# A change to a kernel

A Trainium2 kernel in Tile. Each change is traced through the code before it is run; then its result is given, and at the end why.

## The inputs

From the reference program:

~~~python
D_MODEL = 1024
BATCH = 1
SEQ = 1024
DEPTH = 1
MEM_LEN = 256
POOL_WIDTH = 512
POOL_GROUPS = 4
POOL_GROUP_DIM = POOL_WIDTH // POOL_GROUPS
POOL_WINDOWS = (2, 4, 8, 16)
MEM_HEADS = 4
MEM_HEAD_DIM = 128
MEM_WIDTH = MEM_HEADS * MEM_HEAD_DIM
RWKV_HEAD_DIM = 64
RWKV_WIDTH = D_MODEL
RWKV_HEADS = RWKV_WIDTH // RWKV_HEAD_DIM
DECAY_LORA = 64
ICLR_LORA = 64
VRES_LORA = 32
GATE_LORA = 128
RWKV_COLS = 3 * RWKV_WIDTH + DECAY_LORA + ICLR_LORA + GATE_LORA
N_BRANCH = 3
OFF_Q = POOL_WIDTH
OFF_RWKV = OFF_Q + MEM_WIDTH
OFF_GATE = OFF_RWKV + RWKV_COLS
IN_COLS = OFF_GATE + N_BRANCH * D_MODEL
D_FF = 2816
CONV_WIDTH = 3
NORM_EPS = 1e-6
LNX_EPS = 64e-5
L2_EPS = 1e-12
kernel_name = "hybrid_pool_rwkv7_memxattn_convffn"
~~~

The reference program's inputs, by name, type and shape:

~~~text
x: float32 [1, 1024, 1024]
mem: float32 [1, 256, 1024]
mem_norm: float32 [1024]
norm_mix_pre: float32 [1, 1024]
norm_mix_post: float32 [1, 1024]
w_in: float32 [1, 1024, 7424]
mu_shift: float32 [1, 3328]
pool_w: float32 [1, 4, 128, 128]
pool_b: float32 [1, 512]
pool_scale: float32 [1, 512]
w_proj_pool: float32 [1, 512, 1024]
w_mem_kv: float32 [1, 1024, 1024]
w_proj_mem: float32 [1, 512, 1024]
w0: float32 [1, 1024]
w_up_decay: float32 [1, 64, 1024]
a0: float32 [1, 1024]
w_up_a: float32 [1, 64, 1024]
w_up_g: float32 [1, 128, 1024]
k_k: float32 [1, 1024]
k_a: float32 [1, 1024]
r_k: float32 [1, 16, 64]
ln_x_w: float32 [1, 1024]
ln_x_b: float32 [1, 1024]
v0: float32 [0, 1024]
w_down_v: float32 [0, 1024, 32]
w_up_v: float32 [0, 32, 1024]
w_proj_rwkv: float32 [1, 1024, 1024]
gate_b: float32 [1, 3, 1024]
w_o: float32 [1, 1024, 1024]
norm_ffn_pre: float32 [1, 1024]
norm_ffn_post: float32 [1, 1024]
w_ffn_up: float32 [1, 1024, 5632]
conv_w: float32 [1, 3, 5632]
conv_b: float32 [1, 5632]
w_ffn_down: float32 [1, 2816, 1024]
~~~

## The kernel

This version passes the check below. Parts that the changes do not touch are left out, as marked.

~~~python
import math
from functools import partial
from contextlib import ExitStack
import concourse.bass as bass
import concourse.tile as tile
from concourse import mybir
from concourse._compat import with_exitstack
F32 = mybir.dt.float32
FR = mybir.dt.float32r
AF = mybir.ActivationFunctionType
ALU = mybir.AluOpType
AX = mybir.AxisListType
# ... lines 13 to 15 left out
T = 1024
# ... lines 17 to 30 left out
for _n, _w in (("mem_norm", 8), ("g_mix_pre", 8), ("g_mix_post", 8), ("mu", 26), ("pool_b", 4),
               ("pool_scale", 4), ("w0", 8), ("a0", 8), ("k_k", 8), ("k_a", 8), ("r_k", 8),
# ... lines 33 to 38 left out
def trunk_kernel(ctx: ExitStack, tc: tile.TileContext, xT, memT, pvec, w_in, w_kv, w_upd, w_upg,
                 w_pool, w_ppool, w_pmem, w_prwkv, w_o, w_fup, w_fdn, out):
    nc = tc.nc
    V, A, G, PE, SP = nc.vector, nc.scalar, nc.gpsimd, nc.tensor, nc.sync
    const = ctx.enter_context(tc.tile_pool(name="const", bufs=1))
    wp = ctx.enter_context(tc.tile_pool(name="wp", bufs=1))
    psg = ctx.enter_context(tc.tile_pool(name="psg", bufs=2, space=PSUM))
    psk = ctx.enter_context(tc.tile_pool(name="psk", bufs=1, space=PSUM))
    pss = ctx.enter_context(tc.tile_pool(name="pss", bufs=2, space=PSUM))
# ... lines 48 to 66 left out
    def col(name, i):
        o, w = PV[name]
        return pv[:, o + i:o + i + 1]
# ... lines 70 to 73 left out
    G.affine_select(ident, ident, pattern=[[-1, P]], compare_op=ALU.is_equal, fill=0.0, base=0,
# ... lines 75 to 83 left out
    mstrict = const.tile([P, 64], F32, name="mstrict")
    mincl = const.tile([P, 64], F32, name="mincl")
    smask = const.tile([P, 512], F32, name="smask")
    G.memset(mstrict, 1.0)
    G.memset(mincl, 1.0)
    for lo in (0, 64):
        s = slice(lo, lo + 64)
        G.affine_select(mincl[s], mincl[s], pattern=[[1, 64]], compare_op=ALU.is_ge, fill=0.0,
                        base=0, channel_multiplier=-1)
        G.affine_select(mstrict[s], mstrict[s], pattern=[[1, 64]], compare_op=ALU.is_ge, fill=0.0,
# ... lines 94 to 109 left out
        return (lo_eng or V).tensor_tensor(lo, src, hi.bitcast(F32), op=ALU.subtract)
    hi_on_act, lo_on_dve, last_whi, hold = [False], [False], [None], [None]
    w_queue, whis, spare = [SP], [], [None]
    def split_w(src, hi, lo):
        if hi_on_act[0]:
            i = A.copy(hi, src)
            last_whi[0] = i.ins
            whis.append(i.ins)
            if hold[0] is not None:
                later(i, hold[0])
        else:
            G.tensor_scalar(hi, src, 1.0, 0.0, op0=ALU.mult, op1=ALU.add)
        (V if lo_on_dve[0] else G).tensor_tensor(lo, src, hi.bitcast(F32), op=ALU.subtract)
# ... lines 123 to 127 left out
    def load_w(ap, nk, kp=2, c=None):
        if c is None:
            cls[0] ^= 1
            c = cls[0]
        ps = Ws()
        ps.c = c
# ... lines 134 to 136 left out
    def load_more(ps, ap, k0, n, kp):
        if spare[0] is not None and ps.c == 1 and kp == 2 and k0 == 6:
# ... lines 139 to 144 left out
        if w_queue[0] is A:
            later(ld_, whis[-3])
# ... lines 147 to 149 left out
    last_mm = [None]
    def mm3(ps, w, x, start, stop):
# ... lines 152 to 154 left out
        PE.matmul(ps, wh, xl, start=False, stop=False)
        last_mm[0] = PE.matmul(ps, wl, xh, start=False, stop=stop).ins
        return first
    def gemm(ws, rhs, width=512, behind=None, ps=None, log=None, amid=None):
        if ps is None:
            ps = psg.tile([P, 512], F32, name="psg", tag=f"g{getattr(ws, 'c', 0)}")[:, :width]
        n = len(ws)
        for k in range(n):
            m = mm3(ps, ws[k], rhs(k), k == 0, k == n - 1)
            if k == 0 and behind is not None:
                later(m, behind)
            if log is not None:
                log.append(last_mm[0])
            if amid is not None and k == 3:
# ... lines 169 to 174 left out
    def table(name):
        load = A.preload_act_table_set(name).ins
# ... lines 177 to 179 left out
    def act(dst, src, func, **kw):
        i = A.activation(dst, src, func, **kw).ins
        tc.add_manual_dep(i, phase[0].name, nosync, reason="table")
        phase[1].append(i)
    def rstd(dst, ps, eps_col, scale=1.0):
        act(dst, ps, AF.Ln, bias=eps[:, eps_col:eps_col + 1], scale=scale)
        act(dst, dst, AF.Exp, scale=-0.5)
    def later(i, ins, plain=False):
        tc.add_manual_dep(i if plain else i.ins, ins.name, nosync, reason="order")
    table(LN_EXP)
    rw_ctx = ExitStack()
    rw = rw_ctx.enter_context(tc.tile_pool(name="rw", bufs=1))
# ... lines 192 to 211 left out
    def plain(t0, ws, sum_, amid=None):
        ts_ = slice(t0, t0 + 512)
        pj = [psg.tile([P, 512], F32, name="psg", tag=f"g{w.c}") for w in ws]
        for k in range(KC):
# ... lines 216 to 218 left out
            A.activation(hi, x, AF.Identity, scale=col("g_mix_pre", k))
            V.scalar_tensor_tensor(hl[:, k, ts_], x, col("g_mix_pre", k), hi.bitcast(F32), op0=ALU.mult,
# ... lines 221 to 229 left out
            if amid is not None and k == 3:
                amid()
        return pj
    def x_norm(t0, sum_):
        px = pss.tile([P, 512], F32, name="px", tag="s")
        later(PE.matmul(px, ones, sum_, start=True, stop=True), last_mm[0])
        rstd(xrs_[:, t0:t0 + 512], px, 0)
    late = [None]
    def normed(t0, behind=None, after=None):
        ts_ = slice(t0, t0 + 512)
        for k in range(KC):
            i = V.scalar_tensor_tensor(xr[k][:, ts_], xr[k][:, ts_], col("g_mix_pre", k), xrs_[:, ts_],
                                       op0=ALU.mult, op1=ALU.mult)
            if after is not None:
                later(i, after)
            hi = hh[:, k, ts_]
            i = A.copy(hi, xr[k][:, ts_])
            if behind:
                later(i, behind[2 * k + 1])
            V.tensor_tensor(hl[:, k, ts_], xr[k][:, ts_], hi.bitcast(F32), op=ALU.subtract)
    def scaled(ev, t0, ps):
        V.tensor_tensor(ps, ps, xrs_[:, t0:t0 + 512], op=ALU.mult)
        ev(t0, ps)
# ... lines 253 to 255 left out
        pss_ = [psg.tile([P, 512], F32, name="psg", tag=f"g{ws.c}") for ws in wss]
# ... lines 257 to 266 left out
    def shifted(m, dst):
        zc = wp.tile([P, 1], F32, name="zc", tag="zc", bufs=8)
        def evac(t0, ps):
# ... lines 270 to 273 left out
            else:
                V.scalar_tensor_tensor(d[:, 0:1], zc, col("mu", m), d[:, 0:1], op0=ALU.mult,
                                       op1=ALU.add)
            last_shift[0] = V.scalar_tensor_tensor(d[:, 1:512], ps[:, 0:511], col("mu", m), d[:, 1:512],
                                                   op0=ALU.mult, op1=ALU.add).ins
        return evac
    spills = []
    def spilled(dst, bias=None):
        def evac(t0, ps):
            st = wp.tile([P, 512], F32, name="st", tag="st", bufs=3)
            if bias is None:
                spills.append(A.copy(st, ps).ins)
# ... lines 286 to 290 left out
    lr = lr_ctx.enter_context(tc.tile_pool(name="lr", bufs=1, side="right"))
    ld = lr.tile([P, T], FR, name="ld", tag="ld")
    spare[0] = lr
    la = lr.tile([P, T], FR, name="la", tag="la")
    def up_tiles():
        return (wp.tile([P, 2, P], F32, name="uraw", tag="wraw0", bufs=3),
                wp.tile([P, 2, P], FR, name="uhi", tag="uhi", bufs=2),
                wp.tile([P, P], FR, name="ulo", tag="ulo", bufs=1))
# ... lines 299 to 314 left out
    def start():
        u = rw.tile([P, T], F32, name="lu", tag="X02")
        gl = rw.tile([P, 4, T], FR, name="gl", tag="AR")
# ... lines 318 to 322 left out
        def kv_done(n, t0):
            x_norm(t0, sums[:, n])
            for ev, ps in zip(evs, made[n]):
                scaled(ev, t0, ps)
# ... lines 327 to 336 left out
        def gate(t0):
            s = slice(t0, t0 + 512)
            act(gr[:, 0, s], gr[:, 0, s], AF.Sigmoid)
            gated.append(split(gr[:, 0, s], gl[:, 0, s], gl[:, 1, s]).ins)
        for t0, _ in HALVES:
            for n, (ev, ws) in enumerate(lo_):
                asked = partial(kv_done, 1, 512) if n == 0 and t0 == 0 else None
                scaled(ev, t0, gemm(ws, hrhs(t0), amid=asked))
                if asked:
                    table(SIGMOID)
                if n == 0:
                    gate(t0)
        for t0, _ in HALVES:
            for p in range(8):
                ps_ = slice(p * P, (p + 1) * P)
                ws = Ws([(gl[:, 2, ps_], gl[:, 3, ps_])])
                ws.c = 1
                spilled(d_g[p])(t0, gemm(ws, lambda k: (gl[:, 0, t0:t0 + 512], gl[:, 1, t0:t0 + 512])))
        normed(0, after=kv_first[0])
        normed(512, spills, gated[1])
        late[0] = spills[-1]
        act(u[0:64], u[0:64], AF.Tanh)
        later(phase[1][-1], spills[11], True)
        for q, o, l in ((slice(0, 64), slice(64, 128), ld), (slice(64, 128), slice(0, 64), la)):
            A.copy(l[q], u[q])
            V.tensor_tensor(l[o], u[q], l[q].bitcast(F32), op=ALU.subtract)
        return kv0
    def group_kv(g, kv):
        for i in range(len(kv), 2):
            p = 2 * g + i
            t = rw.tile([P, 2, T], F32, name=f"kv{i}", tag=f"X{i}{2 * g % 3}")
            in_block(16 + p, shifted(8 + p, t[:, 0]))
            in_block(24 + p, shifted(16 + p, t[:, 1]))
            kv.append(t)
        return kv
    Dc = const.tile([P, 8, NCH], F32, name="Dc")
    def square_sums(src, scale, sq, sp):
        for n, (t0, _) in enumerate(HALVES):
            s = slice(t0, t0 + 512)
            for d in (sp[:, 0, s], sq[:, s]):
                later(A.activation(d, src[:, s], AF.Square, scale=scale), late[0])
            V.tensor_tensor(sp[:, 1, s], sq[:, s], sp[:, 0, s].bitcast(F32), op=ALU.subtract)
        for n, (t0, _) in enumerate(HALVES):
            ps = pss.tile([P, 512], F32, name="phd", tag="s")
            PE.matmul(ps, bonesr, sp[:, 0, t0:t0 + 512], start=True, stop=False)
            PE.matmul(ps, bonesr, sp[:, 1, t0:t0 + 512], start=False, stop=True)
            yield slice(t0, t0 + 512), ps
    def rwkv_group(g, kv):
        tagA, tagB, tagC = ([f"X{i}{(2 * g + n) % 3}" for i in range(2)] for n in range(3))
        sp = rw.tile([P, 2, 2, T], FR, name="sp", tag="AR")
        tBN = [rw.tile([P, 2, T], F32, name=f"tBN{i}", tag=tagC[i]) for i in range(2)]
        tHV = rw.tile([P, 2, 2, T], F32, name="tHV", tag="HV")
        def c3(ap):
            return ap.rearrange("p (c s) -> p c s", s=C)
        BKs = [rw.tile([P, NCH, P], F32, name=f"BK{i}", tag=tagB[i]) for i in range(2)]
        def lengths():
            for i in range(2):
                for s, ps in square_sums(kv[i][:, 0], col("k_k", 2 * g + i), tHV[:, i, 1], sp[:, i]):
                    rstd(tHV[:, i, 1, s], ps, 1)
        if g:
            lengths()
            table(SIGMOID)
        for i in range(2):
            p = 2 * g + i
            uh, ul = load_up2(w_upd[p])
            for t0, _ in HALVES:
                s = slice(t0, t0 + 512)
                for e, l, dst, b in ((0, ld, tBN[i][:, 0, s], "w0"), (1, la, tHV[:, i, 0, s], "a0")):
                    ps = psg.tile([P, 512], F32, name="psu", tag="g0")
                    PE.matmul(ps, uh[:, e], l[:, s], start=True, stop=False)
                    PE.matmul(ps, ul[:, e], l[:, s], start=False, stop=True)
                    act(dst, ps, AF.Sigmoid, bias=col(b, p))
        table(LN_EXP)
        if g == 0:
            lengths()
        AR = rw.tile([P, 2, 3, T], F32, name="AR", tag="AR")
        vs = []
        turn = [0]
        def product_bank(name):
            turn[0] = (turn[0] + 1) % 3
            shape = [P, 4, 2, C]
            return pss.tile(shape, F32, name=name, tag="s") if turn[0] else \
                psk.tile(shape, F32, name=name, tag="k")
        for i in range(2):
            p = 2 * g + i
            t0_, t1_ = kv[i][:, 0], kv[i][:, 1]
            t2_, t3_ = tBN[i][:, 0], tBN[i][:, 1]
            t4_, t5_ = tHV[:, i, 0], tHV[:, i, 1]
            r_ = AR[:, i, 1]
            BK = BKs[i]
            V.scalar_tensor_tensor(t5_, t0_, col("k_k", p), t5_, op0=ALU.mult, op1=ALU.mult)
            for t0, _ in HALVES:
                s = slice(t0, t0 + 512)
                V.tensor_tensor_scan(t2_[:, s], smask, t2_[:, s], 0.0, op0=ALU.mult, op1=ALU.add)
            act(t3_, t2_, AF.Exp, scale=-DECAY)
            act(t2_, t2_, AF.Exp, scale=DECAY)
            V.tensor_copy(Dc[:, p], c3(t3_)[:, :, C - 1])
            in_block(8 + p, shifted(p, r_))
            dst = c3(AR[:, i, 0])
            V.scalar_tensor_tensor(dst[:, :, 1:], c3(t5_)[:, :, 1:], -1.0, c3(t3_)[:, :, :C - 1],
                                   op0=ALU.mult, op1=ALU.mult)
            V.tensor_scalar(dst[:, :, 0], c3(t5_)[:, :, 0], -1.0, None, op0=ALU.mult)
            A.copy(AR[64:128, i, 2], AR[64:128, i, 0])
            V.tensor_tensor(t5_, t5_, t4_, op=ALU.mult)
            V.tensor_tensor(BK[:, :, 0:64], c3(t5_), c3(t2_), op=ALU.mult)
            A.copy(BK[64:128, :, 64:128], BK[64:128, :, 0:64])
            A.activation(t4_, t4_, AF.Identity, scale=col("k_a", p), bias=oka[:, p:p + 1])
            V.tensor_tensor(t4_, t4_, t0_, op=ALU.mult)
            V.tensor_tensor(t2_, t4_, t2_, op=ALU.mult)
            A.copy(BK[0:64, :, 64:128], c3(t2_)[0:64])
            A.copy(BK[64:128, :, 0:64], c3(t2_)[64:128])
            V.scalar_tensor_tensor(t0_, r_, col("r_k", p), t4_, op0=ALU.mult, op1=ALU.mult)
            V.tensor_tensor(r_, r_, t3_, op=ALU.mult)
            vs.append(t1_)
        def bonus(i):
            t0_ = kv[i][:, 0]
            for t0, _ in HALVES:
                s = slice(t0, t0 + 512)
                ps = pss.tile([P, 512], F32, name="pbo", tag="s")
                PE.matmul(ps, bones, t0_[:, s], start=True, stop=True)
                V.tensor_tensor(t0_[:, s], vs[i][:, s], ps, op=ALU.mult)
            A.activation(t0_, t0_, AF.Identity, bias=col("ln_b", 2 * g + i))
            SP.dma_start(d_bv[2 * g + i], t0_)
        BK = BKs
        NT = rw.tile([P, 2, NCH, C], F32, name="NT", tag="NT")
        HV = rw.tile([P, 2, NCH, C], F32, name="HV", tag="HV")
        for i in range(2):
            for c0 in (0, 8):
                ps = pss.tile([P, 8, C], F32, name="pv", tag="s")
                for c in range(8):
                    tsl = slice((c0 + c) * C, (c0 + c + 1) * C)
                    PE.matmul(ps[64:128, c], vs[i][0:64, tsl], cent[0:64], start=True, stop=True)
                    PE.matmul(ps[0:64, c], vs[i][64:128, tsl], cent[64:128], start=True, stop=True)
                A.copy(HV[64:128, i, c0:c0 + 8], ps[64:128])
                A.copy(HV[0:64, i, c0:c0 + 8], ps[0:64])
            spill(d_hv, (g, i), HV[:, i])
        RB = [rw.tile([P, 2, NCH, C], F32, name=f"RB{i}", tag=tagC[i]) for i in range(2)]
        BKN = [rw.tile([P, NCH, P], F32, name=f"BKN{i}", tag=tagA[i]) for i in range(2)]
        NTu = NT.rearrange("p i c t -> p (i c) t")
        quads = [(slice(32 * q, 32 * q + 32), slice(32 * (q % 2), 32 * (q % 2) + 32)) for q in range(4)]
        tb0 = None
        for i in range(2):
            us = slice(NCH * i, NCH * i + NCH)
            for c0 in range(0, NCH, 4):
                def bc(m, q):
                    return m[q].unsqueeze(1).broadcast_to([64, 4, C])
                cs = slice(c0, c0 + 4)
                lo, up = slice(0, 64), slice(64, 128)
                ps = product_bank("ps1")
                for c in range(4):
                    t = slice((c0 + c) * C, (c0 + c + 1) * C)
                    PE.matmul(ps[:, c], BK[i][lo, c0 + c], AR[lo, i, 0:2, t], start=True, stop=True)
                A.copy(RB[i][:, 0, cs], ps[:, :, 1])
                V.tensor_tensor(NT[lo, i, cs], ps[lo, :, 0], bc(mstrict, lo), op=ALU.mult)
                V.tensor_tensor(c3(AR[up, i, 0])[:, cs], ps[up, :, 0], bc(mstrict, up), op=ALU.mult)
                ps = product_bank("ps2")
                for c in range(4):
                    t = slice((c0 + c) * C, (c0 + c + 1) * C)
                    PE.matmul(ps[:, c], BK[i][up, c0 + c], AR[up, i, 1:3, t], start=True, stop=True)
                A.copy(RB[i][:, 1, cs], ps[:, :, 0])
                V.tensor_tensor(NT[up, i, cs], ps[up, :, 1], bc(mstrict, up), op=ALU.mult)
                V.tensor_tensor(c3(AR[lo, i, 2])[:, cs], ps[lo, :, 1], bc(mstrict, lo), op=ALU.mult)
            for e in range(2):
                V.tensor_tensor(RB[i][:, e], RB[i][:, e], mincl.unsqueeze(1).broadcast_to([P, NCH, C]),
                                op=ALU.mult)
                spill(d_rb, (g, i, e), RB[i][:, e])
            for e in range(3):
                SP.dma_start(d_ar[:, :, g, i, e].rearrange("c p t -> p c t"),
                             AR[:, i, e].rearrange("p (c t) -> p c t", t=2 * C))
            for b in range(2 if i == 0 else 0):
                bonus(b)
            n = NCH if i == 0 else 8
            for c in range(n):
                A.activation(BK[i][:, c], BK[i][:, c], AF.Identity, scale=Dc[:, 2 * g + i, c:c + 1])
            if n < NCH:
                V.tensor_tensor(BK[i][:, n:], BK[i][:, n:],
                                Dc[:, 2 * g + i, n:].unsqueeze(2).broadcast_to([P, NCH - n, P]), op=ALU.mult)
            for c0 in range(0, NCH, 4):
                ps = pss.tile([P, 4, P], F32, name="pt", tag="s")
                for c in range(4):
                    PE.transpose(ps[:, c], BK[i][:, c0 + c], ident)
                A.copy(BKN[i][:, c0:c0 + 4], ps)
            SP.dma_start(d_bk[:, :, g, i].rearrange("c p u s -> p c (u s)"),
                         BKN[i].rearrange("p (c u) s -> p c (u s)", u=2))
            if i == 0:
                tb0 = rw.tile([P, 2, 32, 32], F32, name="tb0", tag=tagB[0])
            for q, (qs, bs) in enumerate(quads):
                if i == 0 or q < 2:
                    A.copy(tb0[qs, 1, us], NTu[qs, us, bs])
                else:
                    V.tensor_copy(tb0[qs, 1, us], NTu[qs, us, bs])
        nxt = group_kv(g + 1, []) if g < 3 else None
        tb1 = rw.tile([P, 2, 32, 32], F32, name="tb1", tag=tagB[1])
        X, S, S11, tmp = tb0[:, 0], tb0[:, 1], tb1[:, 0], tb1[:, 1]
        solve = V.transpose(X, S.rearrange("p u t -> p t u")).ins
        V.memset(S, 0.0)
        V.memset(S.rearrange("p t s -> p (t s)")[:, 0:1024:33], 1.0)
        for s in range(31):
            n, m = 31 - s, s + 1
            tm = tmp[:, 0:n, 0:m]
            V.tensor_tensor(tm, X[:, s + 1:, s:s + 1].broadcast_to([P, n, m]),
                            S[:, s:s + 1, 0:m].broadcast_to([P, n, m]), op=ALU.mult)
            V.tensor_tensor(S[:, s + 1:, 0:m], S[:, s + 1:, 0:m], tm, op=ALU.add)
        V.transpose(S11.rearrange("p u s -> p s u"), S.rearrange("p t s -> p s t"))
        V.transpose(X.rearrange("p u t -> p t u"), S)
        fill_to(48 * (g + 1))
        if g == 3:
            w_queue[0] = A
            fill_to(256, solve)
        for us in (slice(0, NCH), slice(NCH, 2 * NCH)):
            for q, (qs, bs) in enumerate(quads):
                place = V.tensor_copy(NTu[qs, us, bs], X[qs, us]).ins
        Z = tmp
        ends = [(slice(e, e + 32), slice(e + 32, e + 64)) for e in (0, 64)]
        for u0 in (0, 16):
            us = slice(u0, u0 + 16)
            ps = pss.tile([P, 16, 32], F32, name="pz", tag="s")
            for u in range(16):
                for q0, q1 in ends:
                    m = PE.matmul(ps[q1, u], NTu[q0, u0 + u, 32:64], S11[q0, u0 + u], start=True, stop=True)
                    if u0 == u == 0:
                        later(m, place)
            A.copy(Z[32:64, us], ps[32:64])
            V.tensor_copy(Z[96:128, us], ps[96:128])
            ps = pss.tile([P, 16, 32], F32, name="pw", tag="s")
            for u in range(16):
                for q0, q1 in ends:
                    PE.matmul(ps[q0, u], Z[q1, u0 + u], NTu[q1, u0 + u, 32:64], start=True, stop=True)
            for q0, q1 in ends:
                A.copy(NTu[q0, us, 32:64], ps[q0])
        for i in range(2):
            spill(d_nt, (g, i), NT[:, i])
        return nxt
    def spill(dst, at_, src):
        for n in at_:
            dst = dst[:, :, n]
        SP.dma_start(dst.rearrange("c p t -> p c t"), src.rearrange("p (c u) s -> p c (u s)", u=2))
    gates, ready_y = {}, {}
# ... lines 575 to 581 left out
    def outputs(b, n, q, after):
# ... lines 583 to 587 left out
        ps = pss.tile([P, 512], F32, name="pvar", tag="s")
        m = PE.matmul(ps, bones, q, start=True, stop=True)
        if after is not None:
            later(m, after)
        rstd(q, ps, 2, 1.0 / 64)
        V.tensor_tensor(y_, y_, q_, op=ALU.mult)
# ... lines 594 to 596 left out
    def chain(fills):
        lo, up = slice(0, 64), slice(64, 128)
        ring = rw.tile([P, 2, 8, 3, 2 * C], F32, name="ring", tag="AR")
# ... lines 600 to 603 left out
        held = {}
        due = []
        def load(b):
# ... lines 607 to 610 left out
            due.extend([(ar, d_ar[b].rearrange("p g i e t -> p (g i) e t")),
                        (hv[up, 0], d_hv[b, up].rearrange("p g i (u s) -> p (g i) u s", u=2)),
# ... lines 613 to 617 left out
        def send(n, after=None):
            while due and n:
                i = SP.dma_start(*due.pop(0))
                if after is not None:
                    later(i, after)
# ... lines 623 to 628 left out
        def visit(products, after):
            wide = fill_to(fills(visits[0]))
            visits[0] += 1
            for n, ((out_, l, r), kw) in enumerate(products):
                m = PE.matmul(out_, l, r, **kw)
                if n == 0:
                    later(m, wide)
                if after is not None:
                    later(m, after)
                after = m.ins
            send(1, after)
            return after
# ... lines 641 to 644 left out
        for c in range(NCH):
# ... lines 646 to 652 left out
            py = pss.tile([P, 8, C], F32, name="py", tag="s")
            ke, ko = (up, lo) if c == 0 else (slice(0, P), slice(0, P))
            row = []
            for i in range(8):
                row.append(((pr[up, i], ar[ko, i, 2, t], hv[ko, 1, i, u]), once))
                row.append(((pr[lo, i], ar[ke, i, 0, t], hv[ke, 0, i, u]), once))
            visit(row, ready)
            made = V.tensor_copy(Rs, pr).ins
            pu = bank("pu")
            row = []
            for i in range(8 if c else 0):
                kw = dict(start=i == 0, stop=False)
                row.append(((py[lo, i], hv[lo, 0, i, u], ar[lo, i, 1, t]), kw))
                row.append(((py[up, i], hv[up, 1, i, u], ar[up, i, 1, t]), kw))
            row += [((pu[q, i], nt[q, i, t], Rs[q, i]), once) for i in range(8) for q in (lo, up)]
            last = visit(row, made)
            V.tensor_copy(hv[lo, 0, :, u], pu[lo])
            ready = A.copy(hv[up, 1, :, u], pu[up]).ins
            row = []
            if c + 1 < NCH:
                ph = bank("ph")
                for i in range(8):
                    row.append(((ph[up, i], bk[:, i, u, 64:128], hv[:, 1, i, u]), once))
                    row.append(((ph[lo, i], bk[:, i, u, 0:64], hv[:, 0, i, u]), once))
            for i in range(8):
                kw = dict(start=c == 0 and i == 0, stop=i == 7)
                row.append(((py[lo, i], hv[:, 0, i, u], rb[:, i, 0, t]), kw))
                row.append(((py[up, i], hv[:, 1, i, u], rb[:, i, 1, t]), kw))
            visit(row, ready)
            if c + 1 < NCH:
                hx = held[(c + 1) // 2][2]
                for q, e in ((lo, 0), (up, 1)):
                    if c == 0:
                        ready = V.tensor_copy(hx[q, e, :, 1 - u], ph[q]).ins
                    else:
                        ready = V.tensor_tensor(hx[q, e, :, 1 - u], ph[q], Hd[q], op=ALU.add).ins
                if c + 2 < NCH:
                    if c == 0:
                        V.tensor_copy(Hn, ph)
                    else:
                        V.tensor_tensor(Hn, ph, Hd, op=ALU.add)
                    for i in range(8):
                        A.activation(Hd[:, i], Hn[:, i], AF.Identity, scale=Dc[:, i, c + 1:c + 2])
            A.copy(y[:, :, t], py)
            ready_y[b] = y
            if b:
                outputs(b - 1, 4 * u, root, last)
            if u:
                if b:
                    store(b - 1)
                gate(b)
        for n in (0, 4):
            outputs(b, n, root, None)
        store(b)
    fill = [(j, spilled(d_zp[j])) for j in range(4)] + [(4 + j, spilled(d_zq[j])) for j in range(4)]
    fill += [(34 + j, spilled(d_zg[j], col("gate_b", j))) for j in range(24)]
    filled = []
    def fill_steps(j, evac, behind):
        ws = load_w(w_in[j], KC, c=1)
        for t0, _ in HALVES:
            ps = psg.tile([P, 512], F32, name="psg", tag="g1")
            rhs = hrhs(t0)
            for k in range(KC):
                m = mm3(ps, ws[k], rhs(k), k == 0, k == KC - 1)
                if k == 0 and behind is not None:
                    later(m, behind)
                filled.append(last_mm[0])
                if k == KC - 1:
                    evac(t0, ps)
                yield
    current = [iter(())]
    def fill_to(n, behind=None):
        while len(filled) < n:
            if next(current[0], 0) == 0:
                current[0] = fill_steps(*fill.pop(0), behind)
        return filled[n - 1]
    first_kv = start()
    for lo in (0, 64):
        s = slice(lo, lo + 64)
        V.tensor_scalar(cent[s], ident[s, lo:lo + 64], 1.0, -1.0 / 64, op0=ALU.mult, op1=ALU.add)
    kv = group_kv(0, [first_kv])
    hi_on_act[0] = True
    for g in range(4):
        kv = rwkv_group(g, kv)
    chain(lambda v: 262 + 138 * v // 47)
    covered = fill_to(416)
    w_queue[0] = SP
    spare[0] = None
    rw_ctx.close()
    lr_ctx.close()
    at = ctx.enter_context(tc.tile_pool(name="at", bufs=1))
    oh = [at.tile([P, T], FR, name=f"oh{k}", tag=f"m{k}") for k in range(4)]
    ol = [at.tile([P, T], FR, name=f"ol{k}", tag=f"m{k + 4}") for k in range(4)]
    pb_ctx = ExitStack()
    pb = pb_ctx.enter_context(tc.tile_pool(name="pb", bufs=1))
    kv_ctx = ExitStack()
    kvp = kv_ctx.enter_context(tc.tile_pool(name="kvp", bufs=1))
    kh = kvp.tile([P, 4, 256], FR, name="kh")
    kl = kvp.tile([P, 4, 256], FR, name="kl")
    vh = kvp.tile([P, 4, 2, P], FR, name="vh")
    vl = kvp.tile([P, 4, 2, P], FR, name="vl")
    with tc.tile_pool(name="km", bufs=1) as km:
        mraw = [km.tile([P, 4, 256], F32, name="mraw", tag="mraw", bufs=2) for _ in range(2)]
        mraw = [mraw[k // 4][:, k % 4] for k in range(KC)]
        for k in range(KC):
            SP.dma_start(mraw[k], memT[k * P:(k + 1) * P])
        pmm = pss.tile([P, 512], F32, name="pmm", tag="s")
        total = km.tile([P, 256], F32, name="msq", tag="msq", bufs=2)
        for k in range(KC):
            pool, tag = ((psc, "c"), (psk, "k"))[k % 2]
            sq = pool.tile([P, 256], F32, name="msqp", tag=tag) if k else total
            A.activation(sq, mraw[k], AF.Square)
            if k:
                V.tensor_tensor(total, total, sq, op=ALU.add)
        m = PE.matmul(pmm[:, :256], ones, total, start=True, stop=True)
        later(m, covered)
        last_mm[0] = mem_read = m.ins
        mrs = km.tile([P, 256], F32, name="mrs", tag="msq", bufs=2)
        rstd(mrs, pmm[:, :256], 0)
        mh = km.tile([P, KC, 256], FR, name="mh")
        ml = km.tile([P, KC, 256], FR, name="ml")
        for k in range(KC):
            V.scalar_tensor_tensor(mraw[k], mraw[k], col("mem_norm", k), mrs, op0=ALU.mult,
                                   op1=ALU.mult)
            split(mraw[k], mh[:, k], ml[:, k], V)
        lo_on_dve[0] = True
        def kv_weights(j):
            raw = km.tile([P, KC, P], F32, name="kvr", tag="mraw", bufs=2)
            SP.dma_start(raw, w_kv[j])
            ws = Ws()
            ws.c = 0
            for k in range(0, KC, 2):
                hi, lo = (wp.tile([P, 2, P], FR, name=nm, tag=nm + "0", bufs=4) for nm in ("whi", "wlo"))
                split_w(raw[:, k:k + 2], hi, lo)
                ws.extend((hi[:, e], lo[:, e]) for e in range(2))
            return ws
        def turned(j, vt):
            pvt = psk.tile([P, 2, P], F32, name="pvt", tag="k")
            for m in range(2):
                PE.transpose(pvt[:, m], vt[:, m * P:(m + 1) * P], ident)
            split(pvt, vh[:, j - 4], vl[:, j - 4], V)
        waiting = []
        for j in range(8):
            ws = kv_weights(j) if j > 1 else load_w(w_kv[j], KC, c=0)
            ps = gemm(ws, lambda k: (mh[:, k], ml[:, k]), 256)
            while waiting:
                turned(*waiting.pop())
            if j < 4:
                split_ps(ps, kh[:, j], kl[:, j])
            else:
                vt = km.tile([P, 256], F32, name="vt", tag="msq", bufs=2)
                A.copy(vt, ps)
                waiting.append((j, vt))
        turned(*waiting.pop())
        lo_on_dve[0] = False
    pz_ctx = ExitStack()
    pz = pz_ctx.enter_context(tc.tile_pool(name="pz", bufs=1))
    zs, ph_, pl_ = [], [], []
    def pool_sums(gi):
        win = 2 << gi
        z = pb.tile([P, T], F32, name="tz", tag=f"p{gi}")
        later(SP.dma_start(z, d_zp[gi]), mem_read)
        two = [pb.tile([P, T], F32, name="ts2", tag=f"l{gi}"),
               pz.tile([P, T], F32, name="ts2", tag="ts") if gi else None]
        cur = z
        w = 1
        n = 0
        while w < win:
            nxt = two[n % 2]
            V.tensor_copy(nxt[:, 0:w], cur[:, 0:w])
            V.tensor_tensor(nxt[:, w:], cur[:, w:], cur[:, :T - w], op=ALU.add)
            cur = nxt
            w *= 2
            n += 1
        V.tensor_tensor(cur[:, 0:win], cur[:, 0:win], inv[:, 0:win], op=ALU.mult)
        V.tensor_scalar(cur[:, win:], cur[:, win:], 1.0 / win, None, op0=ALU.mult)
        V.tensor_tensor(z, cur, z, op=ALU.subtract)
        zs.append(z)
    def pool_products(gi):
        pw = load_up(w_pool[gi])
        mx = None
        for t0, _ in HALVES:
            s = slice(t0, t0 + 512)
            zh = pz.tile([P, 512], FR, name="zh", tag="zh")
            zl = pz.tile([P, 512], FR, name="zl", tag="zl")
            split(zs[gi][:, s], zh, zl, V)
            ps = gemm([pw], lambda k: (zh, zl))
            if mx is None:
                mx = pz.tile([P, T], F32, name="mx", tag="ts")
            V.tensor_scalar(mx[:, s], ps, col("pool_b", gi), col("pool_scale", gi), op0=ALU.add,
                            op1=ALU.mult)
        ph_.append(pb.tile([P, T], FR, name="ph_", tag=f"l{gi}"))
        pl_.append(pb.tile([P, T], FR, name="pl_", tag=f"p{gi}"))
        split(mx, ph_[gi], pl_[gi], V)
    SC = 128 ** -0.5
    as_ctx = ExitStack()
    as_ = as_ctx.enter_context(tc.tile_pool(name="as_", bufs=1))
    pool_sums(0)
    pool_sums(1)
    for hd in range(4):
        for t0, _ in HALVES:
            s = slice(t0, t0 + 512)
            q = as_.tile([P, 512], F32, name="q", tag="q", bufs=2)
            SP.dma_start(q, d_zq[hd][:, s])
            qh = as_.tile([P, 512], FR, name="qh", tag="qh")
            ql = as_.tile([P, 512], FR, name="ql", tag="ql")
            split(q, qh, ql, V)
            po = pss.tile([P, 512], F32, name="po", tag="s")
            for u in range(2):
                ps = psg.tile([P, 2, 256], F32, name="psco", tag="g0")
                for tt in range(2):
                    ts_ = slice((2 * u + tt) * P, (2 * u + tt + 1) * P)
                    mm3(ps[:, tt], (qh[:, ts_], ql[:, ts_]), (kh[:, hd], kl[:, hd]), True, True)
                mx = as_.tile([P, 32], F32, name="mxs", tag="mxs", bufs=2)
                V.reduce_max(mx[:, 0:2], ps, axis=AX.X)
                V.tensor_scalar(mx[:, 2:4], mx[:, 0:2], -SC, None, op0=ALU.mult)
                pr = as_.tile([P, 2, 256], F32, name="prb", tag="prb", bufs=2)
                for tt in range(2):
                    act(pr[:, tt], ps[:, tt], AF.Exp, bias=mx[:, 2 + tt:3 + tt], scale=SC,
                        accum_out=mx[:, 4 + tt:5 + tt])
                V.reciprocal(mx[:, 6:8], mx[:, 4:6])
                V.tensor_tensor(pr, pr, mx[:, 6:8].unsqueeze(2).broadcast_to([P, 2, 256]), op=ALU.mult)
                pt = (psc if u else psk).tile([P, 2, 2, P], F32, name="ptr", tag="c" if u else "k")
                for tt in range(2):
                    for m in range(2):
                        PE.transpose(pt[:, m, tt], pr[:, tt, m * P:(m + 1) * P], ident)
                pth = as_.tile([P, 2, 256], FR, name="pth", tag="pth", bufs=2)
                ptl = as_.tile([P, 2, 256], FR, name="ptl", tag="ptl")
                split(pt.rearrange("p m t s -> p m (t s)"), pth, ptl, V)
                for m in range(2):
                    mm3(po[:, u * 256:(u + 1) * 256], (vh[:, hd, m], vl[:, hd, m]), (pth[:, m], ptl[:, m]),
                        m == 0, m == 1)
            split(po, oh[hd][:, s], ol[hd][:, s], V)
        pool_products(hd)
        if hd < 2:
            pool_sums(hd + 2)
        for j, ev in fill[hd + min(hd, 2):hd + min(hd, 2) + (2 if hd < 2 else 1)]:
            in_block(j, ev, 1)
    as_ctx.close()
    pz_ctx.close()
    kv_ctx.close()
    h_ctx.close()
    pmp = ctx.enter_context(tc.tile_pool(name="pmp", bufs=1, side="right"))
    pm = [[pmp.tile([P, 512], F32, name=f"pm{k}{n}", tag=f"n{2 * k + n}") for n in range(2)]
          for k in range(KC)]
    gp_ctx = ExitStack()
    gp = gp_ctx.enter_context(tc.tile_pool(name="gp", bufs=1))
    table(SIGMOID)
    for j in range(8):
        ws = load_w(w_pmem[j], 4)
        for n, (t0, _) in enumerate(HALVES):
            s = slice(t0, t0 + 512)
            SP.dma_start(pm[j][n], d_zg[16 + j][:, s])
            act(pm[j][n], pm[j][n], AF.Sigmoid)
            ps = gemm(ws, lambda k: (oh[k][:, s], ol[k][:, s]))
            V.tensor_tensor(pm[j][n], pm[j][n], ps, op=ALU.mult)
    for j in range(8):
        ws = load_w(w_ppool[j], 4)
        gt = gp.tile([P, T], F32, name="g0", tag="g0", bufs=2)
        SP.dma_start(gt, d_zg[j])
        act(gt, gt, AF.Sigmoid)
        for n, (t0, _) in enumerate(HALVES):
            s = slice(t0, t0 + 512)
            ps = gemm(ws, lambda k: (ph_[k][:, s], pl_[k][:, s]))
            V.tensor_tensor(gt[:, s], gt[:, s], ps, op=ALU.mult)
            V.tensor_tensor(pm[j][n], pm[j][n], gt[:, s], op=ALU.add)
    gp_ctx.close()
    pb_ctx.close()
    y_ctx = ExitStack()
    yp = y_ctx.enter_context(tc.tile_pool(name="yp", bufs=1, side="right"))
    yq = y_ctx.enter_context(tc.tile_pool(name="yq", bufs=1, side="right"))
    yh, yl = [], []
    for k in range(KC):
        yr = yp.tile([P, T], F32, name="yr", tag="yr", bufs=2)
        yk = yp if k < 6 else yq
        yh.append(yk.tile([P, T], FR, name=f"yh{k}"))
        yl.append(yk.tile([P, T], FR, name=f"yl{k}"))
        SP.dma_start(yr, d_y[k])
        split(yr, yh[k], yl[k], V)
    mgh = [at.tile([P, T], FR, name=f"mgh{k}", tag=f"m{k}") for k in range(KC)]
    mgl = [[], []]
    def merge(n, js):
        s = slice(n * 512, n * 512 + 512)
        rhs = lambda k: (yh[k][:, s], yl[k][:, s])
        two = two_gemms([load_w(w_prwkv[j], KC) for j in js[:2]], rhs, 6) if n == 0 else []
        for j in js:
            ws = None if two else load_w(w_prwkv[j], KC)
            gt = yp.tile([P, 512], F32, name="g1", tag="g1", bufs=4)
            SP.dma_start(gt, d_zg[8 + j][:, s])
            act(gt, gt, AF.Sigmoid)
            ps = two.pop(0) if two else gemm(ws, rhs)
            V.tensor_tensor(gt, gt, ps, op=ALU.mult)
            V.tensor_tensor(gt, gt, pm[j][n], op=ALU.add)
            ml_ = pmp.tile([P, 512], FR, name=f"mgl{j}{n}", tag=f"n{2 * j + n}")
            mgl[n].append(ml_)
            split(gt, mgh[j][:, s], ml_, V)
    zcs = {}
    def conv(j, n, src, d):
        if n == 0:
            zcs[j] = const.tile([P, 2], F32, name="zc2", tag="zc2", bufs=16)
        zc = zcs[j]
        A.activation(d, src, AF.Identity, scale=col("cw2", j), bias=col("cb", j))
        V.scalar_tensor_tensor(d[:, 1:], src[:, :511], col("cw1", j), d[:, 1:], op0=ALU.mult, op1=ALU.add)
        V.scalar_tensor_tensor(d[:, 2:], src[:, :510], col("cw0", j), d[:, 2:], op0=ALU.mult, op1=ALU.add)
        if n == 0:
            V.tensor_copy(zc, src[:, 510:512])
        else:
            V.scalar_tensor_tensor(d[:, 0:1], zc[:, 1:2], col("cw1", j), d[:, 0:1], op0=ALU.mult,
                                   op1=ALU.add)
            V.scalar_tensor_tensor(d[:, 0:2], zc, col("cw0", j), d[:, 0:2], op0=ALU.mult, op1=ALU.add)
    cnt = [0, 0]
    def work(e, name):
        cnt[e] = (cnt[e] + 1) % 4
        return pmp.tile([P, 512], F32, name=name, tag=f"n{8 + 4 * e + cnt[e]}")
    def up_block(j, n, ws, amid=None):
        e = j // NF
        d = work(e, ("ug", "uv")[e])
        conv(j, n, gemm(ws, lambda k: (h2h[n][:, k], h2l[n][:, k]), amid=amid), d)
        return d
    def up_act(i, n, ug, uv):
        act(ug, ug, AF.Gelu_apprx_tanh)
        V.tensor_tensor(ug, ug, uv, op=ALU.mult)
# ... lines 975 to 979 left out
    def parts(src, eng):
# ... lines 981 to 988 left out
        for u in range(2):
# ... lines 990 to 992 left out
            if eng is G:
                last_low[0] = low.ins
        return w
    def both(eng, out_, a, b, op, behind=None):
        for u in range(2):
            i = eng.tensor_tensor(out_[u], a[u], b[u], op=op)
            if behind is not None:
                later(i, behind)
    def convolved(z, d, j):
        A.activation(d, z, AF.Identity, scale=col("cw2", j), bias=col("cb", j))
        for n, cw in ((1, "cw1"), (2, "cw0")):
            V.scalar_tensor_tensor(d[:, n:], z[:, :T - n], col(cw, j), d[:, n:], op0=ALU.mult,
                                   op1=ALU.add)
    class Pair:
# ... lines 1007 to 1017 left out
        def weights(self, n):
            if n == 2 and self.s2 is self.s1:
# ... lines 1020 to 1062 left out
        def sum4(self, ps):
            self.p7 = ps
            third = V.tensor_tensor(self.c21, self.u2, ps, op=ALU.add).ins
# ... lines 1066 to 1069 left out
        def sum5(self, ps):
            V.tensor_tensor(self.c12, self.c22, ps, op=ALU.add)
            last_sum[0] = V.tensor_tensor(self.c22, self.c22, self.p7, op=ALU.add).ins
# ... lines 1073 to 1082 left out
    def up_pairs(i0, i1):
# ... lines 1084 to 1087 left out
        for m in range(len(steps) + AHEAD):
            if m < len(steps):
                p, n = steps[m]
                if n == 4 and p is not pairs[-1]:
# ... lines 1092 to 1106 left out
    def norm(pool, acc, after=None):
        w = acc.shape[-1]
        ps = pss.tile([P, 512], F32, name="psn", tag="s")[:, :w]
        mm = PE.matmul(ps, ones, acc, start=True, stop=True)
        if after is not None:
            tc.add_manual_dep(mm.ins, after.name, nosync, reason="order")
        rs = pool.tile([P, 512], F32, name="rs", tag="c" if pool is psc else "rs", bufs=1)[:, :w]
# ... lines 1114 to 1134 left out
    def wo_residual(n, after=None):
        s = slice(n * 512, n * 512 + 512)
        o = os_[n]
        rs = norm(psc, sss[n], after)
# ... lines 1139 to 1142 left out
        for k in range(KC):
# ... lines 1144 to 1148 left out
            V.scalar_tensor_tensor(o[k], o[k], col("g_mix_post", k), rs, op0=ALU.mult,
# ... lines 1150 to 1159 left out
    def wo_norm(n, s2, after=None):
        o = os_[n]
        rs = norm(psc, s2, after)
        new_h2()
        for k in range(KC):
            V.scalar_tensor_tensor(o[k], o[k], col("g_ffn_pre", k), rs, op0=ALU.mult,
# ... lines 1166 to 1176 left out
    pin = last_mm[0]
# ... lines 1178 to 1190 left out
    for _ in wo_norm(0, s2, last_mm[0]):
# ... lines 1192 to 1196 left out
    def begin():
        res.append(wo_residual(1, last_mm[0]))
        s2[0] = next(res[0])
        pins.append(phase[1][-1])
    def end():
        steps.append(wo_norm(1, s2[0], last_mm[0]))
# ... lines 1203 to 1260 left out
    class Sums:
# ... lines 1262 to 1267 left out
        def load(self, e, h, b, **kw):
# ... lines 1269 to 1272 left out
            for dst, rows in parts:
                i = eng.dma_start(dst, rows, **kw)
                later(i, last_mm[0])
        def add(self, e, h, b):
            self.load(e, h, b, accum_op=ALU.add)
    def f_rows(dst, k, n, behind=None):
        i = SP.dma_start(dst, d_f[k][:, n * 512:n * 512 + 512])
        if behind is not None:
            later(i, behind)
# ... lines 1282 to 1285 left out
    def w_raw(k, e, h, behind=None):
        t = wp.tile([P, 512], F32, name="fw", tag="st", bufs=3).rearrange("p (j c) -> p j c", c=P)
        i = SP.dma_start(t, w_fdn[4 * e:4 * e + 4, :, HK * h + k].rearrange("j p c -> p j c"))
        if behind is not None:
            later(i, behind)
# ... lines 1291 to 1314 left out
    def step(x, w, places=None, behind=None):
        n = nstep[0]
        if places is None:
# ... lines 1318 to 1324 left out
        for t, src in (*split_u, (f, x)):
            hi = A.copy(t[0], src)
            if behind is not None:
                later(hi, behind)
            on_pool = n == 1 or t is u and 3 < npass[0] < 7 and n % 2
            low = (G if on_pool else V).tensor_tensor(t[1], src, t[0].bitcast(F32), op=ALU.subtract)
            if n < 8:
                later(low, third if n == 0 else last_low[0] if n == 1 else last_sum[0])
        return [(u[0][:, a], u[1][:, a]) for a in range(4)], f
    log = []
    def down_pass(x, w, n, evac, side={}, post=None):
# ... lines 1336 to 1339 left out
        for k in range(n):
            if k in side:
                side[k]()
            if left and (n < HK or k % 2):
                for i in left.pop(0)():
                    later(i, last_mm[0])
            ws, f = step(x(k), w(k), behind=log[-3] if len(log) > 2 else None)
            if post:
                later(post(k), last_mm[0])
            for a in range(4):
                mm3(banks[a], ws[a], f, k == 0, k == n - 1)
            log.append(last_mm[0])
        left.extend(partial(evac, a, banks[a]) for a in range(4))
    def plus(dst, ps, op=ALU.add, src=None):
        return V.tensor_tensor(dst, dst if src is None else src, ps, op=op)
    def less(dst, ps, src=None):
# ... lines 1356 to 1376 left out
    def evac7(a, ps):
        first = less(c22[a], ps), A.activation(c21[a], ps, AF.Identity, scale=-1.0)
        square(c22[a], ss3[1], a == 0, G)
        A.activation(c22[a], c22[a], AF.Identity, scale=col("g_ffn_post", 4 + a))
# ... lines 1381 to 1410 left out
    def out0(k):
        a_ = accs[0][:, k]
        i = V.scalar_tensor_tensor(a_, a_, col("g_ffn_post", k), rs0[0], op0=ALU.mult, op1=ALU.mult)
        later(i, last_mm[0])
# ... lines 1415 to 1425 left out
    side[4] = lambda: rs0.append(norm(fa, ss3[0], last_mm[0]))
# ... lines 1427 to 1433 left out
    def half_down(h, j):
        qs = slice(256 * h, 256 * h + 256)
        ps = psg.tile([P, 2, 256], F32, name="psg", tag=f"g{j // 2}")
# ... lines 1437 to 1439 left out
        done[0] = V.tensor_tensor(a_, a_, ps, op=ALU.add).ins
# ... lines 1441 to 1445 left out
    def gain(h, j):
        for e in range(2):
            a_ = accs[1][:, j + e, 256 * h:256 * h + 256]
            i = A.activation(a_, a_, AF.Identity, scale=col("g_ffn_post", j + e))
            if j == 0:
                later(i, phase[1][-1])
    def half_norm(parts, after=None):
        ps = pss.tile([P, 512], F32, name="psn", tag="s")[:, :256]
        parts = [x[:, e] for x in parts for e in range(2)]
        for n, x in enumerate(parts):
            mm = PE.matmul(ps, ones, x, start=n == 0, stop=n == len(parts) - 1)
            if n == 0 and after is not None:
                later(mm, after)
# ... lines 1459 to 1461 left out
    def half_out(h, rs, k, kn):
# ... lines 1463 to 1465 left out
        later(i, done[0])
# ... lines 1467 to 1473 left out
    V.tensor_tensor(sq0, sq0, sq1, op=ALU.add)
# ... lines 1475 to 1478 left out
    rs = half_norm([sq0], last_mm[0])
# ... lines 1480 to 1489 left out
def _layout(inp):
# ... lines 1491 to 1498 left out
    parts = {
        "mem_norm": inp["mem_norm"], "g_mix_pre": inp["norm_mix_pre"], "g_mix_post": inp["norm_mix_post"],
        "mu": inp["mu_shift"], "pool_b": inp["pool_b"], "pool_scale": inp["pool_scale"], "w0": inp["w0"],
        "a0": inp["a0"], "k_k": inp["k_k"], "k_a": inp["k_a"], "r_k": inp["r_k"], "ln_w": inp["ln_x_w"],
# ... lines 1503 to 1541 left out
~~~

## The check

Each version is built for the chip and then run in the instruction-level simulator with its race detector on. The run must end, and the outputs must be finite and agree with the reference within bounds. A version can fail by a data race, a semaphore race, a deadlock, NaN or inf, wrong values, a read of memory that it has not written, or a refusal by the build. The simulator fills memory that was never written with NaN and refuses most reads of bytes that still belong to an earlier tile. Tile gives a tile its slot at its first write; tiles of one tag take their slots in the order in which the code first writes them, while other ready work may be reordered; a deadlock over slots is found when the kernel is built.

## Change 1, to the kernel above

~~~diff
--- before.py
+++ after.py
@@ -417,6 +417,12 @@
             shape = [P, 4, 2, C]
             return pss.tile(shape, F32, name=name, tag="s") if turn[0] else \
                 psk.tile(shape, F32, name=name, tag="k")
+        def received(i, after=None):
+            r_, t0_ = AR[:, i, 1], kv[i][:, 0]
+            m = V.scalar_tensor_tensor(t0_, r_, col("r_k", 2 * g + i), tHV[:, i, 0], op0=ALU.mult, op1=ALU.mult)
+            if after is not None:
+                later(m, after)
+            V.tensor_tensor(r_, r_, tBN[i][:, 1], op=ALU.mult)
         for i in range(2):
             p = 2 * g + i
             t0_, t1_ = kv[i][:, 0], kv[i][:, 1]
@@ -445,9 +451,9 @@
             V.tensor_tensor(t2_, t4_, t2_, op=ALU.mult)
             A.copy(BK[0:64, :, 64:128], c3(t2_)[0:64])
             A.copy(BK[64:128, :, 0:64], c3(t2_)[64:128])
-            V.scalar_tensor_tensor(t0_, r_, col("r_k", p), t4_, op0=ALU.mult, op1=ALU.mult)
-            V.tensor_tensor(r_, r_, t3_, op=ALU.mult)
             vs.append(t1_)
+            if i == 0:
+                received(0)
         def bonus(i):
             t0_ = kv[i][:, 0]
             for t0, _ in HALVES:
@@ -488,7 +494,9 @@
                     PE.matmul(ps[:, c], BK[i][lo, c0 + c], AR[lo, i, 0:2, t], start=True, stop=True)
                 A.copy(RB[i][:, 0, cs], ps[:, :, 1])
                 V.tensor_tensor(NT[lo, i, cs], ps[lo, :, 0], bc(mstrict, lo), op=ALU.mult)
-                V.tensor_tensor(c3(AR[up, i, 0])[:, cs], ps[up, :, 0], bc(mstrict, up), op=ALU.mult)
+                masked = V.tensor_tensor(c3(AR[up, i, 0])[:, cs], ps[up, :, 0], bc(mstrict, up), op=ALU.mult)
+                if i == c0 == 0:
+                    received(1, masked.ins)
                 ps = product_bank("ps2")
                 for c in range(4):
                     t = slice((c0 + c) * C, (c0 + c + 1) * C)
~~~

### Trace

1. Hunks in order.
 - Hunk 1 adds `received(i, after)`. It reads `AR[:, i, 1]`, `tHV[:, i, 0]`, `tBN[i][:, 1]` and `col("r_k", 2 * g + i)`, and writes `kv[i][:, 0]` and `AR[:, i, 1]`. Tags involved: "AR", "HV", tagA, tagC.
 - Hunk 2 removes the two vector instructions from the end of the preparation loop and calls `received(0)` there for i == 0 only.
 - Hunk 3 names `masked` and calls `received(1, masked.ins)` in the product loop at i == c0 == 0, between "ps1" and "ps2".

2. Are the operands the same as before? In the loop `t0_` is `kv[i][:, 0]`, `r_` is `AR[:, i, 1]`, `t4_` is `tHV[:, i, 0]`, `t3_` is `tBN[i][:, 1]`, and p is 2g + i. The helper names exactly these. `scalar_tensor_tensor(out, in0, scalar, in1)` keeps its order: r times r_k times t4. All are SBUF [128, 1024] fp32 on the Vector engine and start at partition 0, so they are legal and share a quadrant. The helper's `m` and `r_` are local names and disturb nothing outside.

3. i = 0. After `A.copy(BK[64:128, :, 0:64], c3(t2_)[64:128])`, `vs.append(t1_)` records a view and issues nothing. Then `received(0)` issues the same two instructions with no added edge. For i = 0 the stream is as before.

4. i = 1, who reads the two results? `AR[:, 1, 1]` after the exp factor is read by `AR[lo, i, 0:2, t]` and `AR[up, i, 1:3, t]` at i = 1, and by the `d_ar` transfer of i = 1. All come later in the code than `received(1)`, which sits in the first trip of i = 0. The first trip's "ps1" matmuls read only `AR[lo, 0, 0:2, t]` and `BK[0]`. `kv[1][:, 0]` is read by `bonus(1)`, called after the c0 loop of i = 0. So the values would be right if the instruction can be run.

5. Do the sources of `received(1)` still own their slots at that place? Four tiles matter: `tHV`, `tBN[1]`, `kv[1]` and AR.
 - `kv[1]` has tag X1{2g % 3}, which is tagA[1]. Its successor `BKN[1]` is first written in the transpose loop of i = 1, later than `received(1)`.
 - `tBN[1]` has tagC[1]. Its successor `RB[1]` is first written by `A.copy(RB[i][:, 0, cs], ...)` at i = 1, also later. `RB[0]`, on tagC[0], follows `tBN[0]`, whose last reader is in `received(0)`.
 - AR lives through the group.
 - `tHV` has tag "HV". `HV = rw.tile([P, 2, NCH, C], F32, name="HV", tag="HV")` has the same tag, and `rw` is opened with `bufs=1`; neither call gives its own count. One slot serves both.

6. Where is HV first written? In the "pv" loop: `A.copy(HV[64:128, i, c0:c0 + 8], ps[64:128])`, at i = 0, c0 = 0. In the code this is before the product loop, hence before `received(1)`, which reads `tHV[:, 1, 0]`. Before the change the last reader of `tHV` was the `t4_` product of i = 1 in the preparation loop, ahead of the "pv" loop, so the slot was free. Now that first HV write needs the slot of a tile that still has a reader after it. The release of `tHV` depends on all its accessors, `received(1)` among them.

7. Could other ready work be reordered so that `received(1)` runs first and frees the slot? Its data are ready: `AR[:, 1, 1]`, `tHV[:, 1, 0]` and `kv[1][:, 0]` are all finished in the preparation loop. If nothing else tied it, the scheduler could take it while the HV copy waits. But `later(m, after)` makes the first vector instruction follow `masked`. So the question becomes whether `masked` can be scheduled before the HV copy.

8. What `masked` needs. It reads "ps1" of i = 0, c0 = 0. `turn` starts at 0; `product_bank` sets it to 1, and a nonzero turn takes `pss.tile(..., tag="s")`. The pool `pss` has bufs=2. Tiles of tag "s" get first writes in code order. In this group, ahead of "ps1", stand the four "pv" tiles: (i, c0) = (0, 0), (0, 8), (1, 0), (1, 8).
 - pv(0,0) and pv(0,8) can take the two slots once the earlier "phd" tiles are free.
 - pv(0,0) is read by the two `A.copy` calls into `HV[..., 0, 0:8]`; its release waits for both.
 - pv(0,8) is read by the two copies into `HV[..., 0, 8:16]`; the same.
 - pv(1,0) needs one of these slots, pv(1,8) the other, and "ps1" comes after both.
 With no HV slot no copy can be placed, neither "s" slot is given up, and the matmuls of pv(1,0) cannot be placed, let alone "ps1".

9. The ring closes: the HV copy waits for the release of `tHV`; the release waits for `received(1)`; that waits for `masked` by the manual edge; `masked` waits for the "ps1" matmul; "ps1" waits for an "s" slot behind pv(1,0); that slot waits for the HV copy. Every link is a printed line. It already exists at g = 0 and does not depend on timing. The edge is NoSync, but it is still an ordering edge for the scheduler, so it binds.

10. Could the smaller size of HV help? If C is 64 and NCH 16, HV is 8 KiB per partition against 16 KiB for `tHV`, which might leave the `[:, 1]` half untouched. Slots of a tag are sized to the largest tile and given whole, so partial overlap opens no way out. Nor does "psk" help: only every third product bank uses it, and the first does not.

11. Remaining place: the second instruction of `received(1)`, `V.tensor_tensor(r_, r_, tBN[1][:, 1])`, writes what the first one reads. It is a tracked dependency on one engine. It adds no slot demand, and no PSUM bank is added by the hunk.

12. Weighing. Values and operands are sound; the lifetime of `tHV` is not. Stale data would be the result only if the slot were handed over early, but a slot is handed over after its release, so the scheduler finds no ready instruction instead. The forecast is a slot deadlock found at build, in the first group, on every schedule.

Verdict before the run: it deadlocks (chance of passing: 3 in 100).

### Result

The version deadlocked.

~~~text
DeadlockException: Deadlock detected!
Tile gt_6840 (needed by I-6841, InstDMACopy from kernel.py::587) is waiting for a slot of tag 'la' of pool 'lr' (bufs=1); all of that tag's slots are held by la_220.
Tile pv_1262 (needed by I-1263, InstMatmult from kernel.py::474) is waiting for a slot of tag 's' of pool 'pss' (bufs=2); all of that tag's slots are held by pv_1223, pv_1242.
Tile HV_1222 (needed by I-1240, InstTensorCopy from kernel.py::476) is waiting for a slot of tag 'HV' (without tag= or offset=, a tile's tag is its name) of pool 'rw' (bufs=1); all of that tag's slots are held by tHV_940.
Tile psg_1656 (needed by I-1657, InstMatmult from kernel.py::154) is waiting for a slot of tag 'g0' of pool 'psg' (bufs=2); all of that tag's slots are held by psg_1575, psg_1603.
Tile whi_1715 (needed by I-1718, InstTensorCopy from kernel.py::115) is waiting for a slot of tag 'whi0' of pool 'wp' (bufs=4); all of that tag's slots are held by whi_1633, whi_1639, whi_1645, whi_1651.
Tile wraw_1732 (needed by I-1735, InstDMACopy from kernel.py::144) is waiting for a slot of tag 'wraw0' of pool 'wp' (bufs=3); all of that tag's slots are held by wraw_1714, wraw_1720, wraw_1726.
Tile whi_6129 (needed by I-6132, InstTensorCopy from kernel.py::115) is waiting for a slot of tag 'whi1' of pool 'wp' (bufs=4); all of that tag's slots are held by whi_6049, whi_6055, whi_6061, whi_6067.
If the tiles on a line above must be live at the same time, raise bufs= for their tag or give some of them another tag.
  line 1547, in kernel: nc = build(arrays)
  line 1540, in build: with tile.TileContext(nc) as tc:
~~~

## Trying a fix

Step 9 found this ring: HV_1222, tag 'HV', bufs=1, waits for tHV_940, while pv_1262 waits behind pv_1223 and pv_1242. The postponed reader must not need `tHV`; `kv[i][:, 0]`, already its destination, outlives `received(1)` and can carry the product without another tile.

~~~diff
--- before.py
+++ after.py
@@ -420,5 +420,5 @@
         def received(i, after=None):
             r_, t0_ = AR[:, i, 1], kv[i][:, 0]
-            m = V.scalar_tensor_tensor(t0_, r_, col("r_k", 2 * g + i), tHV[:, i, 0], op0=ALU.mult, op1=ALU.mult)
+            m = V.scalar_tensor_tensor(t0_, r_, col("r_k", 2 * g + i), t0_, op0=ALU.mult, op1=ALU.mult)
             if after is not None:
                 later(m, after)
@@ -448,6 +448,6 @@
             A.copy(BK[64:128, :, 64:128], BK[64:128, :, 0:64])
             A.activation(t4_, t4_, AF.Identity, scale=col("k_a", p), bias=oka[:, p:p + 1])
-            V.tensor_tensor(t4_, t4_, t0_, op=ALU.mult)
-            V.tensor_tensor(t2_, t4_, t2_, op=ALU.mult)
+            V.tensor_tensor(t0_, t4_, t0_, op=ALU.mult)
+            V.tensor_tensor(t2_, t0_, t2_, op=ALU.mult)
             A.copy(BK[0:64, :, 64:128], c3(t2_)[0:64])
             A.copy(BK[64:128, :, 0:64], c3(t2_)[64:128])
~~~

The last access to `tHV` returns to the preparation loop, so HV can take its slot at the first "pv" copy, and "ps1" and `masked` can follow. No tile is added. The old `t0_` has no reader after the product, and each in-place operation uses identical access patterns, so the values stay. `kv[1]` and `tBN[1]` lose their slots only later in the code. The remaining risk is an ordering conflict elsewhere that the deadlock hid, which looks small. Chance of passing: 93 in 100.

The patched version passed the check.

The patch cures the fault and keeps the change: `received(1, masked.ins)` and its edge stay where the change put them. The run confirms that the slots suffice and the values stay within bounds; the patched version was not run on a chip. HV takes its slot at the first "pv" copy, which is its first write, and not before that copy. No printed overlap is given up and no tile is added. A tag of its own for HV would be another place to mend, if SBUF has room, which the printed lines do not show.

## Why change 1 failed

The rule that decides the case: a tag with one slot passes it on only after every access to the old tile, and tiles of one tag are first written in code order. It comes from the way Tile allots slots. Before the change, the `t4_` read of i = 1 at the end of the preparation loop was the last access to `tHV` and stood ahead of every "pv" tile.

On a chip. The build stops while the instructions are being ordered, so no program exists and nothing reaches a chip.

The trace in hindsight. The forecast was right. Steps 6 to 9 decided it and hold. Recounted: `tHV` is 2 x 2 x 1024 x 4 bytes, 16 KiB per partition, and `HV` at C = 64 and NCH = 16 is 8 KiB. Step 10 takes C and NCH conditionally, since their definitions are left out. The failing run bears out step 9, that a NoSync edge binds the ordering, and step 10, that the smaller HV cannot slip in. Step 7's idea that the read could run early without the edge was not run. The patched version keeps that edge and passes, so the edge blocks nothing once the postponed read leaves `tHV` alone.

To carry over. When a read is moved later in the code and made to wait for another instruction, check whether a tile first written in between needs the slot of the tile that is read, and whether the awaited instruction depends, through data, an edge or another slot, on an access to that new tile.
